# A change to a kernel

A Trainium2 kernel in raw Bass. Each change is traced through the code before it is run; then its result is given, and at the end why.

## The inputs

From the reference program:

~~~python
D_MODEL = 1024
BATCH = 1
SEQ = 512
DEPTH = 1
DEC_BATCH = 8
DEC_SEQ = 1
PAST_LEN = 4096
PAGE_SIZE = 128
HEAD_DIM = 64
N_HEADS_TOTAL = D_MODEL // HEAD_DIM
N_ATT_HEADS = N_HEADS_TOTAL // 2
N_RWKV_HEADS = N_HEADS_TOTAL - N_ATT_HEADS
ATT_WIDTH = N_ATT_HEADS * HEAD_DIM
RWKV_WIDTH = N_RWKV_HEADS * HEAD_DIM
DIL_PATTERNS = ((128, 1), (512, 4), (2048, 16))
MAX_WIN = max(w for w, _ in DIL_PATTERNS)
Q_BLOCK = 128
DECAY_LORA = max(32, int(round(1.8 * D_MODEL ** 0.5 / 32.0)) * 32)
AAA_LORA = max(32, int(round(1.8 * D_MODEL ** 0.5 / 32.0)) * 32)
GATE_LORA = max(32, int(round(0.6 * D_MODEL ** 0.8 / 32.0)) * 32)
D_FF = 256 * int(round(8 * D_MODEL / 3 / 256))
CONV_W = 3
LN_EPS = 1e-5
GN_EPS = 64e-5
ALPHA = (2.0 * DEPTH) ** 0.25
BETA = (8.0 * DEPTH) ** -0.25
RW_SPLITS = (RWKV_WIDTH, 2 * RWKV_WIDTH, 3 * RWKV_WIDTH, 3 * RWKV_WIDTH + DECAY_LORA, 3 * RWKV_WIDTH + DECAY_LORA + AAA_LORA)
IN_COLS = 3 * ATT_WIDTH + RW_COLS
~~~

The reference program's inputs, by name, type and shape:

~~~text
x_prompt: float32 [1, 512, 1024]
x_sample: float32 [8, 1, 1024]
cache_k_win: float32 [1, 8, 2048, 8, 64]
cache_v_win: float32 [1, 8, 2048, 8, 64]
state_shift: float32 [1, 8, 1024]
state_wkv: float32 [1, 8, 8, 64, 64]
state_conv: float32 [1, 8, 2, 2816]
w_in: float32 [1, 1024, 3360]
mu_shift: float32 [1, 1824]
w0: float32 [1, 512]
w_lora_up: float32 [1, 64, 512]
a0: float32 [1, 512]
a_lora_up: float32 [1, 64, 512]
g_lora_up: float32 [1, 160, 512]
k_k: float32 [1, 512]
k_a: float32 [1, 512]
r_k: float32 [1, 8, 64]
gn_w: float32 [1, 512]
gn_b: float32 [1, 512]
w_out: float32 [1, 1024, 1024]
ln1_g: float32 [1, 1024]
ln1_b: float32 [1, 1024]
w_ffn_in: float32 [1, 1024, 5632]
conv_w: float32 [1, 3, 2816]
conv_b: float32 [1, 2816]
w_ffn_out: float32 [1, 2816, 1024]
ln2_g: float32 [1, 1024]
ln2_b: float32 [1, 1024]
~~~

## The kernel

This version passes the check below. Parts that the changes do not touch are left out, as marked.

~~~python
import math
from contextlib import ExitStack
import numpy as np
import concourse.bass as bass
from concourse import mybir
F32 = mybir.dt.float32
F32R = mybir.dt.float32r
ALU = mybir.AluOpType
ACT = mybir.ActivationFunctionType
AX = mybir.AxisListType.X
P = 128
D = 1024
T = 512
B = 8
HD = 64
H = 8
AW = H * HD
KT = D // P
# ... lines 19 to 22 left out
TB = T // P
CC = AW // P
XC = T + 2 * B
XH = XC // 2
TC = T + B
TH = TC // 2
ALPHA = 2.0 ** 0.25
# ... lines 30 to 33 left out
N_ATT = 3 * CC
RW_TILES = [24, 25, 26] + list(range(N_ATT, N_ATT + 3 * CC))
J_RS, J_KS, J_VS = 3, 3 + CC, 3 + 2 * CC
SLOTS = [("r", 0), ("r", J_KS), ("r", J_KS + 1), ("r", J_KS + 2), ("r", J_KS + 3), ("a", 0), ("a", 4), ("a", 8),
# ... lines 38 to 42 left out
IN_ORDER = [i if kind == "a" else RW_TILES[i] for kind, i in SLOTS]
N_IN = len(IN_ORDER)
J_WA, J_G = 0, 1
J_V, J_K, J_KK, J_R = (3 + i * CC for i in range(4))
N_RW = N_IN - N_ATT
# ... lines 48 to 60 left out
NPAR = N_RW + 7 * CC + 4 * KT + 4 * FT + 2 + 4
NSB = 3
NKV = 3
# ... lines 64 to 66 left out
S_TICK = 10
# ... lines 68 to 75 left out
C_KK = C_A0 + CC
C_KA = C_KK + CC
# ... lines 78 to 111 left out
    before, upto = k[:, None] < t[None, :], k[:, None] <= t[None, :]
# ... lines 113 to 133 left out
def layer(nc, a):
    perm = ExitStack()
    def sem(name):
        return perm.enter_context(nc.semaphore(name))
# ... lines 138 to 141 left out
    banks = perm.enter_context(nc.psum_tensor("banks", [P, 8, 512], F32))
# ... lines 143 to 146 left out
    par = sb(perm, "par", [P, NPAR])
# ... lines 148 to 151 left out
    mixa_hi = sb(perm, "mixa_hi", [P, CC, TC], F32R)
    mixa_lo = sb(perm, "mixa_lo", [P, CC, TC], F32R)
# ... lines 154 to 172 left out
    rw = sb(mixer, "rw", [P, N_RW + CC, XC])
# ... lines 174 to 176 left out
    aa = sb(mixer, "aa", [P, CC, XC])
# ... lines 178 to 182 left out
    gath = sb(mixer, "gath", [P, CC, 6, B])
    onemka = sb(mixer, "onemka", [P, CC])
    pa = ExitStack()
    x_hi = sb(pa, "x_hi", [P, KT, XC], F32R)
    x_lo = sb(pa, "x_lo", [P, KT, XC], F32R)
# ... lines 188 to 192 left out
    pre = sb(pa, "pre", [P, 2, XC + 4])
# ... lines 194 to 201 left out
    att = sb(pa, "att", [P, N_ATT, XC])
# ... lines 203 to 219 left out
    sprob = sb(pb2, "sprob", [P, NSB, B * H])
# ... lines 221 to 229 left out
    atok = sb(pb2, "atok", [P, AW])
    ktok = sb(pb2, "ktok", [P, AW])
# ... lines 232 to 275 left out
    x_landed = [sem(f"x_landed{k}") for k in range(KT)]
# ... lines 277 to 286 left out
    const_landed = sem("const_landed")
# ... lines 288 to 291 left out
    x_hi_ready = sem("x_hi_ready")
    x_lo_ready = sem("x_lo_ready")
    in_copied = sem("in_copied")
    rw_ready = sem("rw_ready")
    pre_zero = sem("pre_zero")
# ... lines 297 to 306 left out
    a_mix_hi = sem("a_mix_hi")
# ... lines 308 to 320 left out
    s_pback = sem("s_pback")
    s_prob = sem("s_prob")
    s_pv = sem("s_pv")
    s_sum = sem("s_sum")
    s_mix_hi = sem("s_mix_hi")
# ... lines 326 to 329 left out
    lo_act = sem("lo_act")
# ... lines 331 to 342 left out
    ga_done = sem("ga_done")
# ... lines 344 to 351 left out
    y_rows_ps = sem("y_rows_ps")
# ... lines 353 to 355 left out
    bt_ps = sem("bt_ps")
    bt_done = sem("bt_done")
# ... lines 358 to 382 left out
    o_ps = sem("o_ps")
    z_ready = sem("z_ready")
# ... lines 385 to 389 left out
    gn_o = sem("gn_o")
# ... lines 391 to 396 stand in the diff
    n_root = sem("n_root")
# ... lines 398 to 416 left out
    N_CONST = 9
# ... lines 418 to 420 left out
        def own(signal):
            count[signal.name] = count.get(signal.name, 0) + 1
            engine.wait_ge(signal, count[signal.name])
# ... lines 424 to 431 left out
    def unit_of(x, u):
        return x[:, :, u * P:(u + 1) * P] if u < TB else x[:, :, T + 1:XC:2]
    def mixed(x, u):
# ... lines 435 to 440 stand in the diff
        return 2 + p if n == 0 else (2, 6)[p]
    @block.sync
    def _(sp):
        def weights(s):
            n = KT if s < N_IN else k_tiles(s - N_IN)
            if s >= 2:
                sp.wait_ge(w_hi_ready, s - 1)
                if s - 2 < N_IN:
                    sp.wait_ge(w_lo_ready, s - 1)
                else:
                    sp.wait_ge(w_late_ready, s - 1 - N_IN)
            sp.dma_start(w_raw[:, s % 2, 0:n * P], a["w"][s, :, 0:n * P]).then_inc(w_landed[s % 2], 16)
        def bias(h):
            if h >= 2:
                sp.wait_ge(a_biased, H * (h // 2))
            sp.dma_start(abias[:, h % 2, :], a["abias"][h]).then_inc(b_landed[h % 2], 16)
        def keys_of(b):
            r = b % NKV
            sp.wait_ge(kv_zero, min(b, NKV - 1) + 1)
            if b >= NKV:
                sp.wait_ge(s_red, b - NKV + 1)
            rows = a["ck"][b].rearrange("r h d -> r (h d)")
            o = r * NSB * AW
            sp.dma_start(kv[:, o:o + AW], rows[PAST - P:PAST, :]).then_inc(kv_landed[r], 16)
            sp.dma_start(kv[0:96, o + AW:o + 2 * AW], rows[PAST - 512:PAST - 128:4, :]).then_inc(kv_landed[r], 16)
            sp.dma_start(kv[0:96, o + 2 * AW:o + 3 * AW], rows[0:PAST - 512:16, :]).then_inc(kv_landed[r], 16)
        def new_key(b):
            r = b % NKV
            o = r * NSB * AW
            sp.dma_start(kv[96:97, o + AW:o + 2 * AW], srow[b:b + 1, AW:2 * AW]).then_inc(kv_landed[r], 16)
        def query(b):
            if b >= 2:
                sp.wait_ge(s_prod, b - 1)
            sp.dma_start(qs[:, b % 2, :], a["q_rows"][b:b + 1, :].broadcast_to([P, AW])).then_inc(q_landed[b % 2], 16)
        def values_of(v):
            g, t = divmod(v, NSB)
            if v == 0:
                sp.wait_ge(s_red, B)
            if v >= 2:
                sp.wait_ge(s_pv, v - 1)
            for j in range(4):
                b = 4 * g + j
                rows = a["cv"][b].rearrange("r h d -> r (h d)")
                o = (v % 2) * 4 * AW + j * AW
                if t == 0:
                    sp.dma_start(kv[:, o:o + AW], rows[PAST - P:PAST, :]).then_inc(vs_landed[v % 2], 16)
                elif t == 1:
                    sp.dma_start(kv[0:96, o:o + AW], rows[PAST - 512:PAST - 128:4, :]).then_inc(vs_landed[v % 2], 16)
                    sp.dma_start(kv[96:97, o:o + AW], srow[b:b + 1, 2 * AW:3 * AW]).then_inc(vs_landed[v % 2], 16)
# ... lines 490 to 495 stand in the diff
            sp.dma_start(t[:], a[n]).then_inc(const_landed, 16)
# ... lines 497 to 499 left out
        for s in range(2, N_IN):
# ... lines 501 to 507 left out
            if s == 25:
                sp.wait_ge(in_copied, 2 * v_slots[-1] + 2)
                sp.dma_start(a["att_out"], att[:, CC:3 * CC, :]).then_inc(att_left, 16)
        sp.wait_ge(n_spread, CC)
        sp.dma_start(low_up[:], a["own_head"]).then_inc(own_landed, 16)
        sp.wait_ge(w_hi_ready, N_IN)
        sp.wait_ge(w_lo_ready, N_IN)
        for v in range(2):
            sp.dma_start(swk[64 * v:64 * v + 64], a["swkv"][:, 32 * v:32 * v + 32, :]).then_inc(wkv_landed, 16)
        sp.wait_ge(slot_used, N_IN)
        sp.wait_ge(rw_ready, N_RW)
        sp.wait_ge(qb_done, 4 * CC)
        sp.wait_ge(a_mix_hi, CC)
# ... lines 521 to 523 left out
        keys_of(0)
# ... lines 525 to 528 left out
        query(0)
        new_key(0)
        query(1)
# ... lines 532 to 537 stand in the diff
                if q == 3:
                    continue
                sp.dma_start(svec[64 * v:64 * v + 64, q, :],
                             sixr[q * B:q * B + B, :].rearrange("b (h k) -> b h k", k=HD)).then_inc(sv_landed, 16)
# ... lines 542 to 562 stand in the diff
                         ssa[64 * v:64 * v + 64, 1, :]).then_inc(y_landed, 16)
# ... lines 564 to 572 stand in the diff
        sp.dma_start(a["wkv_out"], st[:, NCH, :]).then_inc(outs, 16)
        for l in range(6, L_FF):
            weights(N_IN + l)
        sp.wait_ge(gn_lo, NGN)
        sp.dma_start(cstate[:, :, :], a["cstate"]).then_inc(c_landed, 16)
        for l in range(L_FF, N_LATE):
            weights(N_IN + l)
        sp.wait_ge(tail_done, FT)
        sp.dma_start(a["conv_out"], tail[:, :, :]).then_inc(outs, 16)
        for half in range(2):
            for c in range(0, KT, 2):
                sp.wait_ge(ln_z, 2 * KT + KT * half + c + 2)
                sp.dma_start(a["y_out"][:, c:c + 2, span(half)], z[:, c:c + 2, span(half)]).then_inc(outs, 16)
        sp.wait_ge(outs, 16 * (3 + KT))
    @block.gpsimd
    def _(pool):
        own = settled(pool)
# ... lines 590 to 596 left out
        pool.memset(pre[:, :, 0:1], 0.0).then_inc(pre_zero, 1)
        own(pre_zero)
        pool.wait_ge(slot_used, N_IN)
        for r in range(NKV):
            pool.memset(kv[96:P, r * NSB * AW:(r + 1) * NSB * AW], 0.0).then_inc(kv_zero, 1)
            own(kv_zero)
        def products(b):
            r = b % NKV
            pool.wait_ge(kv_landed[r], 64 * (b // NKV + 1))
            pool.wait_ge(q_landed[b % 2], 16 * (b // 2 + 1))
            rows = kv[:, r * NSB * AW:(r + 1) * NSB * AW].rearrange("p (t n) -> p t n", t=NSB)
# ... lines 608 to 615 stand in the diff
            return x.unsqueeze(2).broadcast_to([P, 32, HD])
# ... lines 617 to 626 stand in the diff
        step(swt[:, :, :], vals(sval[:, :]), keys(2), ALU.mult)
        step(swk, swk, swt[:, :, :], ALU.add)
        step(swt[:, :, :], swk, keys(0), ALU.mult)
        def gate_parts(u):
# ... lines 631 to 636 left out
            pool.tensor_tensor(unit(gw_gate[:, u % 2, 0, :], u), unit(gsb, u),
                               par[:, C_GW:C_GW + CC].unsqueeze(2).broadcast_to([P, CC, w]), ALU.mult).then_inc(gn_g, 1)
# ... lines 639 to 642 left out
        def odd_low(half, i):
# ... lines 644 to 646 left out
            pool.tensor_tensor(x1_lo[:, x, span(half)], z[:, x, span(half)], x1_hi[:, x, span(half)].bitcast(F32),
                               ALU.subtract).then_inc(ln_lo_odd, 1)
# ... lines 649 to 668 left out
    def _(ac):
        own = settled(ac)
        def w_high(s):
# ... lines 672 to 674 left out
            ac.activation(w_hi[:, s % 2, :], w_raw[:, s % 2, :], ACT.Copy).then_inc(w_hi_ready, 1)
            own(w_hi_ready)
        def late_high(l):
            n, s = k_tiles(l), N_IN + l
            ac.wait_ge(w_landed[s % 2], 16 * (s // 2 + 1))
            if l < 2:
                ac.wait_ge(sw_y, 1)
            elif l < L_FF:
                ac.wait_ge(o_ps, min(4 * (l - 1), 2 * KT))
            elif l < L_FF + RING:
                ac.wait_ge(o_ps, Z_B + 2 * (l - L_FF + 1))
            elif l < L_DOWN + RING:
                ac.wait_ge(late_used, l - RING - L_FF + 1)
            else:
# ... lines 689 to 701 stand in the diff
                ac.wait_ge(half_used, s + 1)
            else:
                ac.wait_ge(slot_used, s + 1)
            lo = half * XH
            if kind == "a":
                if half == 0:
                    ac.wait_ge(x_lo_ready, KT)
                out = att[:, i, lo:lo + XH]
            else:
# ... lines 711 to 713 left out
                if r == 0:
                    ac.wait_ge(pre_zero, 1)
                out = pre[:, r % 2, 1 + lo:1 + lo + XH]
            ac.activation(out, banks[:, (2 * s + half) % 3, 0:XH], ACT.Copy).then_inc(in_copied, 1)
# ... lines 718 to 797 left out
        def rows_copy(i):
            ac.wait_ge(s_rows_ps, i + 1)
            ac.activation(srow[0:B, i * AW:(i + 1) * AW], banks[0:B, 7, :], ACT.Copy).then_inc(s_rows, 1)
            own(s_rows)
# ... lines 802 to 805 left out
        def x0_copy(n):
            for g in range(2):
                ac.wait_ge(x0_ps, 2 * n + g + 1)
                ac.activation(xx[:, 4 * g:4 * g + 4, 0, :],
                              banks[:, 4 * g, 0:256].rearrange("p (h s) -> p h s", h=4), ACT.Copy).then_inc(x0_done, 1)
                own(x0_done)
# ... lines 812 to 816 left out
        def wu_copy(n):
            for g, b in enumerate((3, 6)):
                ac.wait_ge(wu_ps, 2 * n + g + 1)
                ac.activation(nwu[:, 4 * g:4 * g + 4, :], banks[:, b, :].rearrange("p (h v) -> p h v", h=4),
                              ACT.Copy, scale=-1.0).then_inc(wu_done, 1)
                own(wu_done)
        def ny_copy(n):
            ac.wait_ge(ny_ps, n + 1)
            for j, b in enumerate((6, 2)):
                for c in range(CC):
                    x = slice(c * HD, (c + 1) * HD)
                    ins = ac.activation(nv[:, j, x], banks[:, b, x], ACT.Copy, scale=dec[:, c, 2 * n + j:2 * n + j + 1])
                ins.then_inc(nv_done, 1)
                own(nv_done)
            for j, b in enumerate((6, 2)):
                q = 2 * n + j
                ac.activation(yy[:, :, q * CH:(q + 1) * CH],
                              banks[:, b, 256:512].rearrange("p (c t) -> p c t", c=CC), ACT.Copy)\
                    .then_inc(y0_done, 1)
                own(y0_done)
# ... lines 837 to 844 stand in the diff
                own(bt_done)
        ac.wait_ge(ga_done, 1)
        ac.activation(gath[:, :, 1, :], gath[:, :, 1, :], ACT.Exp, scale=-DEC).then_inc(ga_exp, 1)
        own(ga_exp)
        ac.wait_ge(ends_in, 2 * CC)
        ac.activation(dec[:, :, :], dec[:, :, :], ACT.Exp, scale=DEC).then_inc(ends_done, 1)
# ... lines 851 to 860 stand in the diff
        for tb in range(1, TB):
            vt_copy(tb)
        for c in range(CC):
            ac.wait_ge(bo_done, c + 1)
            ac.activation(rw[:, J_V + c, :], rw[:, J_V + c, :], ACT.Identity, bias=col(C_GB + c)).then_inc(vb_done, 1)
            own(vb_done)
# ... lines 867 to 886 stand in the diff
        def gate_copy(u):
            ac.wait_ge(gate_ps, u + 1)
            if u >= 1:
                ac.wait_ge(gn_g, 2 * u)
            w = CC * (P if u < TB else B)
            ac.activation(gsb[:, 0:w], banks[:, 5, 0:w], ACT.Copy).then_inc(gn_gs, 1)
            own(gn_gs)
# ... lines 894 to 907 left out
        def gn_high(u):
# ... lines 909 to 918 stand in the diff
        own(s_mix_hi)
        ac.wait_ge(y_rows_ps, 1)
# ... lines 921 to 927 stand in the diff
        gn_root(0)
        gn_high(0)
        gate_copy(1)
        gn_square(1)
        late_high(3)
# ... lines 933 to 970 left out
        for half in range(2):
# ... lines 972 to 1016 left out
        def l2_shift(half, c):
            ac.wait_ge(ln_n, 2 * KT + KT * half + c + 1)
            ac.activation(z[:, c, span(half)], z[:, c, span(half)], ACT.Identity, bias=col(C_L2B + c)).then_inc(ln_z, 1)
# ... lines 1020 to 1033 left out
    def _(ve):
        own = settled(ve)
        chain = [0]
        def link(ins):
            chain[0] += 1
            ins.then_inc(dve, 1)
            ve.wait_ge(dve, chain[0])
        def tt(out, a0, a1, op):
            return ve.tensor_tensor(out, a0, a1, op)
        def stt(out, a0, s, a1, op0, op1):
            return ve.scalar_tensor_tensor(out, a0, s, a1, op0, op1)
        def w_low(s):
            ve.wait_ge(w_hi_ready, s + 1)
# ... lines 1047 to 1058 stand in the diff
        def shift(s):
            j = SLOTS[s][1]
            r = RW_SEQ.index(j)
            ve.wait_ge(in_copied, 2 * s + 2)
            cur, prev = pre[:, r % 2, 1:1 + XC], pre[:, r % 2, 0:XC]
            out = rw[:, place(j), :]
            link(tt(out, prev, cur, ALU.subtract))
            stt(out, out, col(C_MU + j), cur, ALU.mult, ALU.add).then_inc(rw_ready, 1)
            own(rw_ready)
        def soft(u):
# ... lines 1069 to 1075 left out
            stt(x, banks[:, 6 + u % 2, 0:n], HD ** -0.5, abias[:, h % 2, T - n:T], ALU.mult, ALU.add).then_inc(a_biased, 1)
# ... lines 1077 to 1085 left out
        def mix_lo(c):
            ve.wait_ge(a_mix_hi, c + 1)
            tt(mixa_lo[:, c, 0:T], banks[:, 5, :], mixa_hi[:, c, 0:T].bitcast(F32), ALU.subtract).then_inc(a_mix_lo, 1)
            own(a_mix_lo)
# ... lines 1090 to 1092 left out
        def decay_sums(c):
# ... lines 1094 to 1099 left out
            tt(x, x, refs[:, c, :].unsqueeze(2).broadcast_to([P, NCH, CH + 1]), ALU.subtract).then_inc(ends_in, 1)
# ... lines 1101 to 1104 left out
        def key_norm(c):
# ... lines 1106 to 1109 left out
            tt(kk2, kk2, banks[:, b:b + 2, 0:XH], ALU.mult).then_inc(kk_ap, 1)
# ... lines 1111 to 1113 left out
            link(tt(aa[:, c, :], kk, aa[:, c, :], ALU.mult))
        def transform(c):
            link(stt(yy[:, c, :], rw[:, J_R + c, :], col(C_RK + c), rw[:, J_K + c, :], ALU.mult, ALU.mult))
            ve.wait_ge(edec_done, 2 * c + 2)
            for x, e in ((rw[:, J_KK + c, 0:T], edec[:, 0, :, 0:CH]), (rw[:, J_R + c, 0:T], edec[:, 0, :, 1:CH + 1]),
                         (aa[:, c, 0:T], edec[:, 1, :, 1:CH + 1]), (rw[:, J_K + c, 0:T], edec[:, 1, :, 1:CH + 1])):
                x = x.rearrange("p (n t) -> p n t", t=CH)
# ... lines 1121 to 1131 stand in the diff
            if 3 <= s < 3 + CC:
                decay_sums(s - 3)
            if s == 7:
# ... lines 1135 to 1139 left out
                tt(kbig[:, :].rearrange("p (g t) -> p g t", g=4), knorm[:, :].unsqueeze(1).broadcast_to([P, 4, SUM]),
                   par[:, C_QUAD:C_QUAD + 4].unsqueeze(2).broadcast_to([P, 4, SUM]), ALU.mult).then_inc(n_inv, 1)
                own(n_inv)
                ve.wait_ge(lora_out, 2 * CC)
                ve.tensor_copy(gath[:, :, 1, :], yy[:, :, T + 1:XC:2]).then_inc(ga_done, 1)
# ... lines 1145 to 1148 left out
            k = s - S_TICK
            if 0 <= k < TICKS:
                for p in range(2):
                    soft(2 * k + p)
                for p in range(2):
# ... lines 1154 to 1163 stand in the diff
            hs = slice(4 * g, 4 * g + 4)
            link(tt(lower[:, hs, :, :].rearrange("p (c b) a s -> p b c (a s)", b=2),
                    banks[:, 4 * g:4 * g + 2, 0:256].rearrange("p b (c s) -> p b c s", c=2),
                    causal[:, 2 * CH:4 * CH].unsqueeze(1).unsqueeze(1).broadcast_to([P, 2, 2, 2 * CH]), ALU.mult))
            tt(xx[:, hs, 1, :], eye.unsqueeze(1).broadcast_to([P, 4, CH]), lower[:, hs, 1, :], ALU.subtract)\
# ... lines 1169 to 1236 left out
        def s_score(b):
            r = b % NKV
            ve.wait_ge(s_prod, b + 1)
            ve.tensor_reduce(sscore[:, :, b * H:(b + 1) * H],
                             kv[:, r * NSB * AW:(r + 1) * NSB * AW].rearrange("p (t h d) -> p t h d", t=NSB, d=HD),
                             AX, ALU.add).then_inc(s_red, 1)
            own(s_red)
# ... lines 1244 to 1249 left out
        def s_scaled():
            ve.wait_ge(s_exp, 1)
            link(ve.reciprocal(sstat[:, 2:3], sstat[:, 1:2]))
            ve.tensor_scalar(ssoft, ssoft, sstat[:, 2:3], None, ALU.mult).then_inc(s_prn, 1)
            own(s_prn)
        def own_heads(g):
            ve.wait_ge(own_landed, 16)
            ve.wait_ge(s_pv, NSB * (g + 1))
            tt(sown[:, g, :], banks[:, 7, :], low_up[:, :], ALU.mult).then_inc(s_own, 1)
            own(s_own)
        def state_sum(i):
            if i == 0:
                ve.wait_ge(sw_a, 1)
            else:
                ve.wait_ge(sw_a, 7)
# ... lines 1265 to 1275 stand in the diff
                if n == 0 and l == 1:
                    value_mask(0, 0)
                    value_mask(0, 1)
                if n >= 1 and l == 1:
# ... lines 1280 to 1299 stand in the diff
                for g in range(2):
# ... lines 1301 to 1305 left out
                if l == 3 and n >= 1:
# ... lines 1307 to 1317 stand in the diff
            ve.wait_ge(o_ps, (Z_A, Z_B)[half] + m + 1)
            tt(z[:, m, span(half)], z[:, m, span(half)], banks[:, 2 * (m % 2), 0:TH], ALU.add).then_inc(z_ready, 1)
            own(z_ready)
        def gn_gted(u):
            ve.wait_ge(n_sq, SQ_G + u + 1)
            ve.wait_ge(gn_g, 2 * u + 1)
            tt(unit(gyc, u), unit(banks[:, 4, :], u), unit(gw_gate[:, u % 2, 0, :], u), ALU.mult).then_inc(gn_ya, 1)
# ... lines 1325 to 1332 left out
        def gn_out(u):
            ve.wait_ge(n_spread, SP_G + u + 1)
            link(tt(unit(gyc, u), unit(gyc, u), unit(banks[:, 4, :], u), ALU.mult))
            ve.wait_ge(gn_g, 2 * u + 2)
            tt(unit(gyc, u), unit(gyc, u), unit(gw_gate[:, u % 2, 1, :], u), ALU.add).then_inc(gn_o, 1)
            own(gn_o)
        def gn_low(u):
# ... lines 1340 to 1385 stand in the diff
        gn_gted(4)
# ... lines 1387 to 1402 left out
        def ln_centre(half, i):
            ve.wait_ge(ln_mb, half + 1)
            x = z[:, 2 * i:2 * i + 2, span(half)]
            tt(x, x, across(1), ALU.subtract).then_inc(ln_c, 1)
# ... lines 1407 to 1544 left out
    def _(pe):
        def mm(out, l, r, start=True, stop=True):
            return pe.matmul(out, l, r, start=start, stop=stop)
        def in_product(s, beside):
            pe.wait_ge(w_lo_ready, s + 1)
            for half in range(2):
                g = 2 * s + half
                if g >= 3:
                    pe.wait_ge(in_copied, g - 2)
# ... lines 1554 to 1561 stand in the diff
                    if i < KT - 1:
                        beside(half, i)
                ins.then_inc(slot_used if half else half_used, 1)
        def v_tokens(c):
# ... lines 1566 to 1568 left out
            else:
                pe.wait_ge(a_pt, 2 * (S_VTOK[c] - S_TICK - 2) + 1)
# ... lines 1571 to 1660 left out
        def vt_rows(tb):
            if tb == 0:
                pe.wait_ge(rw_ready, N_RW)
            else:
                pe.wait_ge(vt_done, tb)
            for c in range(CC):
                ins = pe.transpose(banks[:, 6, c * P:(c + 1) * P], rw[:, J_V + c, tb * P:tb * P + P], ident[:, :])
            ins.then_inc(vt_ps, 1)
# ... lines 1669 to 1691 left out
        def decode_back():
            pe.wait_ge(s_prn, 1)
            for t in range(NSB):
                ins = pe.transpose(banks[:, 7, t * B * H:(t + 1) * B * H], ssoft[:, t * P:(t + 1) * P],
                                   ident[0:B * H, 0:B * H])
            ins.then_inc(s_pback, 1)
        def decode_values(v):
            g, t = divmod(v, NSB)
            landed = (4, 8, 16)[v // 2] if v % 2 == 0 else (8, 12, 16)[v // 2]
            pe.wait_ge(s_prob, 1)
            pe.wait_ge(vs_landed[v % 2], 16 * landed)
            if v == NSB:
                pe.wait_ge(s_own, 1)
            for j in range(4):
                ins = mm(banks[32 * j:32 * j + 32, 7, :], sprob[:, t, 32 * g:32 * g + 32],
                         kv[:, (v % 2) * 4 * AW + j * AW:(v % 2) * 4 * AW + (j + 1) * AW], t == 0, t == NSB - 1)
            ins.then_inc(s_pv, 1)
        def decode_sums():
            pe.wait_ge(s_own, 2)
            for g in range(2):
                for c in range(CC):
                    ins = mm(banks[:, 7, c * B + 4 * g:c * B + 4 * g + 4], sown[:, g, c * P:(c + 1) * P],
                             par[:, C_QUAD:C_QUAD + 4])
            ins.then_inc(s_sum, 1)
# ... lines 1716 to 1758 left out
        def start_inverse(n, g):
            pe.wait_ge(xt_done, 2 * n + g + 1)
            for i in range(4):
                for j in range(2):
                    ins = mm(banks[rows(1 - j), 4 * g, i * CH:(i + 1) * CH], xx[rows(j), 4 * g + i, 1, :],
                             level[rows(j), NLEV, :])
            ins.then_inc(x0_ps, 1)
# ... lines 1766 to 1851 left out
        def state_outputs(n):
# ... lines 1853 to 1855 left out
            for j in range(2):
# ... lines 1857 to 1859 left out
                for c in range(CC):
                    for p in range(2):
                        ins = mm(banks[rows(p), 2, c * P + j * CH:c * P + (j + 1) * CH], st[rows(p), q, c * HD:(c + 1) * HD],
                                 rw[rows(p), J_R + c, q * CH:(q + 1) * CH])
            ins.then_inc(yi_ps, 1)
        def to_tokens(n, i):
            if i >= 1:
                pe.wait_ge(bt_done, 3 * n + i)
            elif n == 0:
# ... lines 1869 to 1875 stand in the diff
        pe.wait_ge(in_copied, 2 * N_IN)
        pe.wait_ge(a_biased, UNITS)
        pe.wait_ge(a_pt, UNITS)
        pe.wait_ge(a_mix_hi, CC)
        pe.wait_ge(a_mix_lo, CC)
        inverse_scores(0, 0)
        inverse_scores(0, 1)
# ... lines 1883 to 1893 stand in the diff
                if n >= 1 and l <= 3:
                    (value_side, solved, step_terms)[l - 1](n - 1)
                if n >= 1 and l == 1:
# ... lines 1897 to 1904 stand in the diff
                    value_terms(n - 1)
                if (n, l) == (0, 1):
# ... lines 1907 to 1918 stand in the diff
                    if l == NLEV - 1 and g == 0 and n >= 1:
                        chain_step(2 * n - 1)
                    if l == NLEV - 1 and g == 1:
                        to_tokens(n, 0)
# ... lines 1923 to 1930 stand in the diff
            if n + 1 < TB:
                start_inverse(n + 1, 0)
# ... lines 1933 to 1939 stand in the diff
        def parts(out, l, c0, count, hi, lo, cols, first, last, beside=None):
            wh, wl = w_at(l)
            for k in range(count):
                c = slice((c0 + k) * P, (c0 + k + 1) * P)
                xh, xl = hi(k)[:, cols], lo(k)[:, cols]
                mm(out, wh[:, c], xh, first and k == 0, False)
                mm(out, wh[:, c], xl, False, False)
                ins = mm(out, wl[:, c], xh, False, last and k == count - 1)
# ... lines 1948 to 1961 stand in the diff
            if half == 0:
                pe.wait_ge(gn_lo, TB - 1)
                pe.wait_ge(z_ready, Z_A + (0 if m < 2 else m - 1))
            else:
                pe.wait_ge(gn_lo, NGN)
                pe.wait_ge(z_ready, Z_A + KT - 1 + m if m < 2 else Z_B + m - 1)
            parts(banks[:, 2 * (m % 2), 0:TH], L_RW + m // 2, CC * (m % 2), CC, lambda k: mixb_hi[:, k, :],
                  lambda k: mixb_lo[:, k, :], span(half), True, True).then_inc(o_ps, 1)
        def gate(u):
            if u == 0:
                pe.wait_ge(lo_act, 2)
# ... lines 1973 to 1998 left out
        def gn_spread(u):
# ... lines 2000 to 2004 left out
            for c in range(CC):
# ... lines 2006 to 2054 stand in the diff
            for g in range(4):
                ins = mm(banks[32 * g:32 * g + 32, at[0], at[1]:at[1] + Q], ones32[:, :], x[:, g * Q:(g + 1) * Q], first, last)
            return ins
        def spread(b, src):
            for g in range(4):
                ins = mm(banks[:, b, g * Q:(g + 1) * Q], lsel[:, g, :], src)
            return ins
        def ln_sum(half, c):
            pe.wait_ge(z_ready, (Z_A, Z_B)[half] + c + 1)
# ... lines 2064 to 2221 left out
        for half in range(2):
# ... lines 2223 to 2238 left out
def kernel(**inputs):
# ... lines 2240 to 2263 left out
    arrays.update(
        x=channel_major(np.concatenate([xp, pairs])),
        xc=channel_major(np.concatenate([xp, xs])),
        x_last=np.concatenate([xp[-1:], xs]),
        w=slots,
        par=np.concatenate(rows).T,
# ... lines 2270 to 2300 left out
~~~

## The check

Each version is built for the chip and then run in the instruction-level simulator with its race detector on. The run must end, and the outputs must be finite and agree with the reference within bounds. A version can fail by a data race, a semaphore race, a deadlock, NaN or inf, wrong values, a read of memory that it has not written, or a refusal by the build. The simulator fills memory that was never written with NaN and refuses most reads of bytes that still belong to an earlier tile.

## Change 1, to the kernel above

~~~diff
--- before.py
+++ after.py
@@ -391,6 +391,7 @@
     gn_hi = sem("gn_hi")
     gn_lo = sem("gn_lo")
     z_landed = sem("z_landed")
+    zb_landed = sem("zb_landed")
     c_landed = sem("c_landed")
     n_sq = sem("n_sq")
     n_sum = sem("n_sum")
@@ -435,6 +436,8 @@
         return x[:, :, u * P:(u + 1) * P] if u < TB else x[:, :, T:TC]
     def span(half):
         return slice(half * TH, (half + 1) * TH)
+    def attn_part(t):
+        return 2 * (t // 4) + t % 2, t // 2 % 2
     def post_bank(n, p):
         return 2 + p if n == 0 else (3, 6)[p]
     def value_bank(n, p):
@@ -490,6 +493,11 @@
                 else:
                     sp.dma_start(kv[0:96, o:o + AW], rows[0:PAST - 512:16, :]).then_inc(vs_landed[v % 2], 16)
         weights(0)
+        for half in range(2):
+            for q in range(KT // 2):
+                x = slice(half * XH, (half + 1) * XH)
+                sp.dma_start(att[:, 2 * q:2 * q + 2, x], a["x"][:, 2 * q:2 * q + 2, x])\
+                    .then_inc(x_landed[4 * half + q], 16)
         weights(1)
         for n, t in (("par", par), ("ident", ident), ("low_up", low_up), ("ksel", ksel), ("centre", centre),
                      ("ones32", ones32), ("hsel", hsel), ("level", level), ("causal", causal)):
@@ -532,6 +540,7 @@
         for b in range(1, NKV):
             keys_of(b)
             new_key(b)
+        query(2)
         sp.wait_ge(ga_row, 1)
         for v in range(2):
             for q in range(6):
@@ -542,21 +551,19 @@
             sp.dma_start(sval[64 * v:64 * v + 64, :],
                          sixr[3 * B:4 * B, :].rearrange("b (h k) -> b h k", k=HD)[:, :, 32 * v:32 * v + 32])\
                 .then_inc(sv_landed, 16)
-        for b in range(2, B):
+        for b in range(NKV, B):
             query(b)
-            if b + 1 < B:
-                keys_of(b + 1)
-                new_key(b + 1)
+            keys_of(b)
+            new_key(b)
         sp.wait_ge(att_left, 16)
         sp.dma_start(gate_up[:], a["gate_up"]).then_inc(gate_landed, 16)
         sp.dma_start(gsel[:], a["gsel"]).then_inc(sel_landed, 16)
         sp.dma_start(lsel[:], a["lsel"]).then_inc(sel_landed, 16)
-        for v in range(4):
-            values_of(v)
+        values_of(0)
+        values_of(1)
         sp.wait_ge(sw_a, 6)
         for v in range(2):
             sp.dma_start(a["swkv_out"][:, 32 * v:32 * v + 32, :], swk[64 * v:64 * v + 64]).then_inc(state_left, 16)
-        values_of(4)
         sp.wait_ge(sw_y, 1)
         for v in range(2):
             sp.dma_start(yrow[:, :].rearrange("b (h k) -> b h k", k=HD)[:, :, 32 * v:32 * v + 32],
@@ -564,9 +571,12 @@
         sp.wait_ge(state_left, 32)
         weights(N_IN)
         weights(N_IN + 1)
-        values_of(5)
-        sp.wait_ge(bt_ps, 3 * TB)
-        sp.dma_start(z[:, :, :], a["xc"]).then_inc(z_landed, 16)
+        for v in range(2, 6):
+            values_of(v)
+        sp.wait_ge(bt_ps, 3 * TB - 2)
+        sp.dma_start(z[:, 0:CC, :], a["xc"][:, 0:CC, :]).then_inc(z_landed, 16)
+        sp.wait_ge(bt_ps, 3 * TB - 1)
+        sp.dma_start(z[:, CC:KT, :], a["xc"][:, CC:KT, :]).then_inc(zb_landed, 16)
         for l in range(2, 6):
             weights(N_IN + l)
         sp.wait_ge(st_done, NCH)
@@ -608,8 +618,6 @@
             pool.tensor_tensor(rows, rows, qs[:, b % 2, :].unsqueeze(1).broadcast_to([P, NSB, AW]), ALU.mult)\
                 .then_inc(s_prod, 1)
             own(s_prod)
-        for b in range(B):
-            products(b)
         def keys(q):
             return svec[:, q, :].unsqueeze(1).broadcast_to([P, 32, HD])
         def vals(x):
@@ -617,10 +625,14 @@
         def step(out, a0, a1, op):
             pool.tensor_tensor(out, a0, a1, op).then_inc(sw_a, 1)
             own(sw_a)
+        for b in range(NKV):
+            products(b)
         pool.wait_ge(wkv_landed, 32)
         pool.wait_ge(sv_landed, 12 * 16)
         step(swt[:, :, :], swk, keys(4), ALU.mult)
         step(swk, swk, keys(1), ALU.mult)
+        for b in range(NKV, B):
+            products(b)
         pool.wait_ge(sw_sa, 1)
         step(swt[:, :, :], vals(ssa[:, 0, :]), keys(5), ALU.mult)
         step(swk, swk, swt[:, :, :], ALU.subtract)
@@ -689,13 +701,15 @@
                 ac.wait_ge(late_used, 2 * FT + l - RING - L_DOWN + 1)
             ac.activation(w_at(l)[0][:, 0:n * P], w_raw[:, s % 2, 0:n * P], ACT.Copy).then_inc(w_hi_ready, 1)
             own(w_hi_ready)
-        for k in range(KT):
-            ac.dma_start(att[:, k, :], a["x"][:, k, :]).then_inc(x_landed[k], 16)
+        ac.wait_ge(pre_zero, 1)
+        ac.activation(pre[:, 1, 0:1], pre[:, 1, 0:1], ACT.Copy)
         w_high(0)
-        for k in range(KT):
-            ac.wait_ge(x_landed[k], 16)
-            ac.activation(x_hi[:, k, :], att[:, k, :], ACT.Copy).then_inc(x_hi_ready, 1)
-            own(x_hi_ready)
+        for half in range(2):
+            for q in range(KT // 2):
+                x, t = slice(half * XH, (half + 1) * XH), slice(2 * q, 2 * q + 2)
+                ac.wait_ge(x_landed[4 * half + q], 16)
+                ac.activation(x_hi[:, t, x], att[:, t, x], ACT.Copy).then_inc(x_hi_ready, 1)
+                own(x_hi_ready)
         def evac(s, half):
             kind, i = SLOTS[s]
             if half == 0:
@@ -837,8 +851,8 @@
         def token_copy(n):
             for i in range(3):
                 ac.wait_ge(bt_ps, 3 * n + i + 1)
-                if i < 2:
-                    ac.activation((atok if i == 0 else ktok)[:, :], banks[:, 6, :], ACT.Copy).then_inc(bt_done, 1)
+                if i != 1:
+                    ac.activation((atok if i else ktok)[:, :], banks[:, 6, :], ACT.Copy).then_inc(bt_done, 1)
                 else:
                     ac.activation(rhs2[:, :, 0:HD], banks[:, 6, :].rearrange("p (h k) -> p h k", h=H), ACT.Copy)\
                         .then_inc(bt_done, 1)
@@ -851,10 +865,11 @@
         own(ends_done)
         ac.wait_ge(slot_used, N_IN)
         ac.wait_ge(a_mix_lo, CC)
-        for i in range(3):
-            rows_copy(i)
+        rows_copy(0)
+        x0_copy(0)
+        rows_copy(1)
         vt_copy(0)
-        x0_copy(0)
+        rows_copy(2)
         ac.wait_ge(ga_ps, 1)
         ac.activation(sixr[:, :], banks[0:6 * B, 7, :], ACT.Copy).then_inc(ga_row, 1)
         own(ga_row)
@@ -867,20 +882,24 @@
         ac.wait_ge(att_left, 16)
         for n in range(TB):
             if n >= 1:
+                if n == TB - 1:
+                    ac.wait_ge(s_pback, 1)
+                    ac.activation(sprob[:, :, :], banks[:, 7, 0:NSB * B * H].rearrange("p (t n) -> p t n", t=NSB),
+                                  ACT.Copy).then_inc(s_prob, 1)
+                    own(s_prob)
                 b1_copy(n - 1)
                 wu_copy(n - 1)
+                if n == TB - 1:
+                    ac.activation(rw[:, J_G:J_G + 2, :], rw[:, J_G:J_G + 2, :], ACT.Sigmoid).then_inc(lo_act, 1)
+                    own(lo_act)
                 if n == 2:
                     ac.wait_ge(s_max, 1)
                     ac.activation(ssoft, ssoft, ACT.Exp, bias=sstat[:, 0:1], accum_out=sstat[:, 1:2]).then_inc(s_exp, 1)
                     own(s_exp)
-                    ac.wait_ge(s_pback, 1)
-                    ac.activation(sprob[:, :, :], banks[:, 7, 0:NSB * B * H].rearrange("p (t n) -> p t n", t=NSB),
-                                  ACT.Copy).then_inc(s_prob, 1)
-                    own(s_prob)
+                ny_copy(n - 1)
                 if n == TB - 1:
-                    ac.activation(rw[:, J_G:J_G + 2, :], rw[:, J_G:J_G + 2, :], ACT.Sigmoid).then_inc(lo_act, 1)
-                    own(lo_act)
-                ny_copy(n - 1)
+                    late_high(0)
+                    late_high(1)
             token_copy(n)
             if n + 1 < TB:
                 x0_copy(n + 1)
@@ -909,10 +928,9 @@
             ac.wait_ge(gn_o, u + 1)
             ac.activation(mixed(mixb_hi, u), unit(gyc, u), ACT.Copy).then_inc(gn_hi, 1)
             own(gn_hi)
-        late_high(0)
-        late_high(1)
         b1_copy(TB - 1)
         wu_copy(TB - 1)
+        gate_copy(0)
         ac.wait_ge(s_sum, 1)
         ac.activation(mixa_hi[:, :, T:TC], banks[:, 7, 0:CC * B].rearrange("p (c b) -> p c b", c=CC), ACT.Copy)\
             .then_inc(s_mix_hi, 1)
@@ -921,7 +939,6 @@
         ac.activation(yy[:, :, T + 1:XC:2], banks[:, 7, CC * B:2 * CC * B].rearrange("p (c b) -> p c b", c=CC), ACT.Copy)\
             .then_inc(y_dec, 1)
         own(y_dec)
-        gate_copy(0)
         gn_square(0)
         ny_copy(TB - 1)
         late_high(2)
@@ -1047,12 +1064,12 @@
             tt(w_lo[:, s % 2, :], w_raw[:, s % 2, :], w_hi[:, s % 2, :].bitcast(F32), ALU.subtract).then_inc(w_lo_ready, 1)
             own(w_lo_ready)
         w_low(0)
-        for k in range(KT):
-            ve.wait_ge(x_hi_ready, k + 1)
-            tt(x_lo[:, k, :], att[:, k, :], x_hi[:, k, :].bitcast(F32), ALU.subtract).then_inc(x_lo_ready, 1)
-            own(x_lo_ready)
-        ve.wait_ge(const_landed, 16 * N_CONST)
-        link(ve.tensor_scalar(onemka[:, :], par[:, C_KA:C_KA + CC], -1.0, 1.0, ALU.mult, ALU.add))
+        for half in range(2):
+            for q in range(KT // 2):
+                x, t = slice(half * XH, (half + 1) * XH), slice(2 * q, 2 * q + 2)
+                ve.wait_ge(x_hi_ready, 4 * half + q + 1)
+                tt(x_lo[:, t, x], att[:, t, x], x_hi[:, t, x].bitcast(F32), ALU.subtract).then_inc(x_lo_ready, 1)
+                own(x_lo_ready)
         link(ve.memset(ones, 1.0))
         link(ve.memset(kbig[:, 0:NCH * (CH + 1):CH + 1], 0.0))
         link(ve.memset(cum[:, :, :, 0:1], 0.0))
@@ -1121,11 +1138,14 @@
                 tt(x, x, e, ALU.mult).then_inc(qb_done, 1)
                 own(qb_done)
         for s in range(N_IN + 1):
-            if s >= 1 and SLOTS[s - 1][0] == "r":
+            if s == 1:
+                ve.wait_ge(const_landed, 16 * N_CONST)
+                link(ve.tensor_scalar(onemka[:, :], par[:, C_KA:C_KA + CC], -1.0, 1.0, ALU.mult, ALU.add))
+            if 1 <= s < N_IN and SLOTS[s - 1][0] == "r":
                 shift(s - 1)
             if s + 1 < N_IN:
                 w_low(s + 1)
-            if s >= S_TICK + TB + 1 and (s - S_TICK - 1) % TB == 0:
+            if S_TICK + TB + 1 <= s < N_IN and (s - S_TICK - 1) % TB == 0:
                 mix_lo((s - S_TICK - 1) // TB - 1)
             if 2 <= s < 2 + CC:
                 key_in(s - 2)
@@ -1154,10 +1174,6 @@
                     scale(2 * k + p)
             if s in S_SHAPE:
                 transform(S_SHAPE.index(s))
-        for q, src in ((0, rw[:, J_R:J_R + CC]), (2, rw[:, J_K:J_K + CC]), (3, rw[:, J_V:J_V + CC]),
-                       (4, rw[:, J_KK:J_KK + CC]), (5, aa)):
-            ve.tensor_copy(gath[:, :, q, :], src[:, :, T + 1:XC:2]).then_inc(ga_done, 1)
-            own(ga_done)
         eye = level[:, NLEV, :]
         def inverse_start(n, g):
             ve.wait_ge(sc_ps, 2 * n + g + 1)
@@ -1265,11 +1281,16 @@
             ve.tensor_reduce(ssa[:, i, :], swt[:, :, :], AX, ALU.add).then_inc(sw_y if i else sw_sa, 1)
             own(sw_y if i else sw_sa)
         ve.wait_ge(slot_used, N_IN)
-        ve.wait_ge(a_mix_hi, CC)
+        mix_lo(CC - 1)
         ve.wait_ge(ends_done, 1)
         inverse_start(0, 0)
         inverse_start(0, 1)
+        shift(N_IN - 1)
         key_masks(0)
+        for q, src in ((0, rw[:, J_R:J_R + CC]), (2, rw[:, J_K:J_K + CC]), (3, rw[:, J_V:J_V + CC]),
+                       (4, rw[:, J_KK:J_KK + CC]), (5, aa)):
+            ve.tensor_copy(gath[:, :, q, :], src[:, :, T + 1:XC:2]).then_inc(ga_done, 1)
+            own(ga_done)
         for n in range(TB):
             for l in range(1, NLEV):
                 halves(n, l)
@@ -1280,20 +1301,19 @@
                     key_masks(n)
                 if n >= 1 and l in (2, 3):
                     value_mask(n, l - 2)
-                if n == 0 and l >= 4:
-                    s_score(l - 4)
+                if (n, l) == (0, 5):
+                    s_score(0)
                 if n == 1:
-                    s_score(l + 1)
+                    s_score(l)
                 if (n, l) == (2, 1):
-                    s_score(B - 1)
-                if (n, l) == (2, 2):
+                    state_sum(0)
+                if n == 2 and l in (2, 3):
+                    s_score(l + 4)
+                if (n, l) == (2, 4):
                     s_shifted()
-                    state_sum(0)
-                if (n, l) == (2, 3):
-                    s_scaled()
-                if (n, l) == (3, 2):
+                if (n, l) == (3, 1):
                     state_sum(1)
-                if (n, l) == (3, 3):
+                if (n, l) == (3, 4):
                     own_heads(0)
                 if l == 5 and n >= 1:
                     chain_state(2 * n - 1)
@@ -1307,11 +1327,14 @@
                     transitions(n - 1)
                 if l == 4 and n >= 1:
                     chain_state(2 * n - 2)
+                if (n, l) == (2, 4):
+                    s_scaled()
             if n >= 1:
                 add_y(n - 1)
-        def attn_sum(m, half):
-            ve.wait_ge(o_ps, 2 * m + half + 1)
-            stt(z[:, m, span(half)], z[:, m, span(half)], ALPHA, banks[:, half, 0:TH], ALU.mult, ALU.add)\
+        def attn_sum(t):
+            m, half = attn_part(t)
+            ve.wait_ge(o_ps, t + 1)
+            stt(z[:, m, span(half)], z[:, m, span(half)], ALPHA, banks[:, t % 2, 0:TH], ALU.mult, ALU.add)\
                 .then_inc(z_ready, 1)
             own(z_ready)
         def rwkv_sum(half, m):
@@ -1340,46 +1363,47 @@
             ve.wait_ge(gn_hi, u + 1)
             tt(mixed(mixb_lo, u), unit(gyc, u), mixed(mixb_hi, u).bitcast(F32), ALU.subtract).then_inc(gn_lo, 1)
             own(gn_lo)
+        ve.wait_ge(z_landed, 16)
+        attn_sum(0)
         own_heads(1)
-        ve.wait_ge(z_landed, 16)
-        attn_sum(0, 0)
+        attn_sum(1)
         ve.wait_ge(s_mix_hi, 1)
         tt(mixa_lo[:, :, T:TC], banks[:, 7, 0:CC * B].rearrange("p (c b) -> p c b", c=CC),
            mixa_hi[:, :, T:TC].bitcast(F32), ALU.subtract).then_inc(s_mix_lo, 1)
         own(s_mix_lo)
-        attn_sum(0, 1)
         transitions(TB - 1)
-        attn_sum(1, 0)
-        attn_sum(1, 1)
+        attn_sum(2)
+        attn_sum(3)
         gn_gted(0)
-        attn_sum(2, 0)
+        attn_sum(4)
         chain_state(NCH - 2)
         gn_recip(0)
-        attn_sum(2, 1)
+        attn_sum(5)
         chain_state(NCH - 1)
         add_y(TB - 1)
         gn_out(0)
         gn_low(0)
-        attn_sum(3, 0)
-        attn_sum(3, 1)
+        attn_sum(6)
+        attn_sum(7)
         gn_gted(1)
-        attn_sum(4, 0)
+        ve.wait_ge(zb_landed, 16)
+        attn_sum(8)
         gn_recip(1)
-        attn_sum(4, 1)
+        attn_sum(9)
         gn_out(1)
         gn_low(1)
-        attn_sum(5, 0)
+        attn_sum(10)
         gn_gted(2)
-        attn_sum(5, 1)
+        attn_sum(11)
         gn_recip(2)
-        attn_sum(6, 0)
+        attn_sum(12)
         gn_out(2)
         gn_low(2)
-        attn_sum(6, 1)
+        attn_sum(13)
         gn_gted(3)
-        attn_sum(7, 0)
+        attn_sum(14)
         gn_recip(3)
-        attn_sum(7, 1)
+        attn_sum(15)
         gn_out(3)
         gn_low(3)
         rwkv_sum(0, 0)
@@ -1554,8 +1578,8 @@
                 out, cols = banks[:, g % 3, 0:XH], slice(half * XH, (half + 1) * XH)
                 for i in range(KT):
                     wh, wl = (w[:, s % 2, i * P:(i + 1) * P] for w in (w_hi, w_lo))
-                    if g == 0:
-                        pe.wait_ge(x_lo_ready, i + 1)
+                    if g < 2 and i % 2 == 0:
+                        pe.wait_ge(x_lo_ready, 4 * g + i // 2 + 1)
                     mm(out, wh, x_hi[:, i, cols], i == 0, False)
                     mm(out, wh, x_lo[:, i, cols], False, False)
                     ins = mm(out, wl, x_hi[:, i, cols], False, i == KT - 1)
@@ -1869,7 +1893,7 @@
                 pe.wait_ge(vt_done, TB)
             else:
                 pe.wait_ge(y0_done, 2 * n - 1)
-            x = (aa[:, 0:CC, :], rw[:, J_K:J_K + CC, :], rw[:, J_KK:J_KK + CC, :])[i]
+            x = (rw[:, J_K:J_K + CC, :], rw[:, J_KK:J_KK + CC, :], aa[:, 0:CC, :])[i]
             for c in range(CC):
                 ins = pe.transpose(banks[:, 6, c * P:(c + 1) * P], x[:, c, n * P:n * P + P], ident[:, :])
             ins.then_inc(bt_ps, 1)
@@ -1883,11 +1907,10 @@
         key_scores(0)
         token_rows(0)
         start_inverse(0, 0)
+        start_inverse(0, 1)
         token_rows(1)
-        start_inverse(0, 1)
         vt_rows(0)
         token_rows(2)
-        vt_rows(1)
         for n in range(TB):
             for l in range(1, NLEV):
                 half_products(n, l)
@@ -1897,8 +1920,6 @@
                     key_scores(n)
                 if n >= 1 and l in (2, 3):
                     value_scores(n, l - 2)
-                if (n, l) == (2, 4):
-                    decode_back()
                 if n >= 1 and l == 4:
                     if n >= 2:
                         chain_step(2 * n - 2)
@@ -1907,12 +1928,14 @@
                     value_scores(0, 0)
                     value_scores(0, 1)
                     gathered()
-                if (n, l) in ((0, 2), (0, 3)):
-                    vt_rows(l)
-                if (n, l) == (2, 5):
-                    decode_values(0)
-                if n == 3 and l != 3:
-                    decode_values((1, 2, 0, 3, 4)[l - 1])
+                    vt_rows(1)
+                if (n, l) == (0, 2):
+                    vt_rows(2)
+                    vt_rows(3)
+                if n == 3 and l <= 3:
+                    decode_values(l - 1)
+                if (n, l) == (3, 5):
+                    decode_values(3)
                 for g in range(2):
                     if l == NLEV - 1 and n + 1 < TB:
                         inverse_scores(n + 1, g)
@@ -1923,8 +1946,10 @@
                     full_products(n, l, g)
                 if n == 0 and l >= 2:
                     bonus(l - 2)
-                if (n, l) == (2, 1):
+                if (n, l) == (2, 3):
                     decode_scores()
+                if (n, l) == (2, 5):
+                    decode_back()
             to_tokens(n, 1)
             if n >= 1:
                 state_outputs(n - 1)
@@ -1933,7 +1958,6 @@
             to_tokens(n, 2)
             if n + 1 < TB:
                 start_inverse(n + 1, 1)
-        decode_values(NKV + 2)
         pe.wait_ge(d_done, 2 * (NLEV - 1) * TB)
         pe.wait_ge(st_done, NCH - 2)
         pe.wait_ge(yi_done, TB - 1)
@@ -1948,14 +1972,14 @@
                 if beside and k < count - 1:
                     beside(k)
             return ins
-        def attn_out(m, half):
-            n = 2 * m + half
+        def attn_out(t):
+            m, half = attn_part(t)
             pe.wait_ge(w_late_ready, m // 2 + 1)
-            if n >= 2:
-                pe.wait_ge(z_ready, n - 1)
-            if n == 1:
+            if t >= 2:
+                pe.wait_ge(z_ready, t - 1)
+            if t == 2:
                 pe.wait_ge(s_mix_lo, 1)
-            parts(banks[:, half, 0:TH], m // 2, CC * (m % 2), CC, lambda k: mixa_hi[:, k, :], lambda k: mixa_lo[:, k, :],
+            parts(banks[:, t % 2, 0:TH], m // 2, CC * (m % 2), CC, lambda k: mixa_hi[:, k, :], lambda k: mixa_lo[:, k, :],
                   span(half), True, True).then_inc(o_ps, 1)
         def rwkv_out(half, m):
             pe.wait_ge(w_late_ready, L_RW + m // 2 + 1)
@@ -2006,49 +2030,51 @@
                 ins = mm(banks[:, 4, c * w:(c + 1) * w], gsel[:, c, :], grs[:, 0:w])
             ins.then_inc(n_spread, 1)
         value_side(TB - 1)
-        decode_sums()
-        attn_out(0, 0)
+        decode_values(4)
+        attn_out(0)
         solved(TB - 1)
-        attn_out(0, 1)
+        decode_values(5)
+        attn_out(1)
         gate(0)
         step_terms(TB - 1)
+        decode_sums()
         pe.wait_ge(y_landed, 32)
         for c in range(CC):
             ins = pe.transpose(banks[:, 7, CC * B + c * B:CC * B + (c + 1) * B], yrow[:, c * P:(c + 1) * P],
                                ident[0:B, 0:B])
         ins.then_inc(y_rows_ps, 1)
-        attn_out(1, 0)
-        attn_out(1, 1)
+        attn_out(2)
+        attn_out(3)
         gn_centre(0)
         value_terms(TB - 1)
-        attn_out(2, 0)
+        attn_out(4)
         chain_step(NCH - 2)
         gn_var(0)
-        attn_out(2, 1)
+        attn_out(5)
         chain_step(NCH - 1)
         state_outputs(TB - 1)
         gn_spread(0)
-        attn_out(3, 0)
+        attn_out(6)
         gate(1)
-        attn_out(3, 1)
+        attn_out(7)
         gn_centre(1)
-        attn_out(4, 0)
+        attn_out(8)
         gn_var(1)
-        attn_out(4, 1)
+        attn_out(9)
         gn_spread(1)
         gate(2)
-        attn_out(5, 0)
+        attn_out(10)
         gn_centre(2)
-        attn_out(5, 1)
+        attn_out(11)
         gn_var(2)
-        attn_out(6, 0)
+        attn_out(12)
         gn_spread(2)
         gate(3)
-        attn_out(6, 1)
+        attn_out(13)
         gn_centre(3)
-        attn_out(7, 0)
+        attn_out(14)
         gn_var(3)
-        attn_out(7, 1)
+        attn_out(15)
         gn_spread(3)
         gate(4)
         def chunk_sums(at, x, first, last):
~~~

### Trace

1. Hunks in order.
- `zb_landed` and `attn_part(t)` are new.
- SP now loads `att` in column halves and tile pairs, on `x_landed[4*half+q]`.
- `query(2)` moves ahead of the `ga_row` wait, and keys and queries run for b = 3..7.
- `values_of(2..5)` follow `weights(N_IN+1)`. The `z` load splits on `bt_ps` 10 and 11.
- Pool splits the products 3 + 5 around two state steps.
- ACT gets a dummy activation on `pre[:, 1, 0:1]`, eight paired x_hi copies, swapped `token_copy` targets, a new copy order, and earlier `sprob`, `late_high(0/1)` and `gate_copy(0)`.
- DVE gets paired x_lo, a later `onemka`, and moved `mix_lo(3)`, `shift(N_IN-1)`, `gath`, scores and sums. `attn_sum` takes t.
- PE gets new x waits, a new `to_tokens` order, and moved `vt_rows`, decode work, `attn_out(t)` and `decode_sums`.

2. Input load. XC = 528, XH = 264. (half, q) = (0,0) writes tiles 0,1 and signals `x_landed[0]`; (1,3) signals `x_landed[7]`. ACT increments `x_hi_ready` to 4*half+q+1, and DVE waits on the same number. PE, with g = 0, i = 0 waits 1, and i = 6 waits 4; g = 1 waits 5..8. Each pair covers tiles i and i+1. The total stays 8 = KT, so evac's `x_lo_ready, KT` keeps its meaning.

3. Dummy activation. Does a reader meet an unwritten byte? `ac.wait_ge(pre_zero, 1)` follows the pool memset of `pre[:, :, 0:1]`. The write carries no increment, but DVE reads column 0 after `in_copied`, raised by later ACT instructions. The ScalarE queue is strict FIFO by the Trainium skill's TensorE page, and earlier code relies on a last-only increment in `ny_copy`. Many semaphored ACT instructions lie between.

4. DVE input loop. N_IN = 12 + 15 = 27. `onemka` and the const wait come at s = 1, before `shift(0)` reads `par`. mix_lo at s = 15, 19, 23 gives c = 0..2; s = 27 is excluded, and `mix_lo(CC - 1)` replaces it after `slot_used`. PE's `a_mix_lo, CC` comes before `inverse_scores`, so DVE supplies it first. `shift(26)` now follows `inverse_start(0, 1)`; `vt_rows(0)` waits `rw_ready, N_RW`. Whether `key_scores(0)` needs tile 26 lies in omitted lines.

5. First copies. PE issues token_rows(0), start_inverse(0,0), (0,1), token_rows(1), vt_rows(0), token_rows(2). ACT takes rows 0, x0 for both g, rows 1, vt 0, rows 2. The orders match with no cycle.

6. Keys. products(0..2) need `query(2)`, which waits s_prod 1, before `ga_row`: available. Pool then waits `sv_landed` 192, fed by ga_row and `gathered()` on PE. DVE `s_score(0)` is at (0,5), 1..5 at n = 1, 6 and 7 at (2,2) and (2,3): eight in order. keys_of(3) waits s_red 1, and query(7) waits s_prod 6. `state_sum(0)` at (2,1) waits sw_a 1, which pool reaches before products(3). Pool's `sw_sa` wait after products(7) is met by DVE in (2,1). state_sum(1) waits 7, the last step. This chain moves.

7. Decode softmax. PE `decode_scores` ends (2,3) after s_score(7). DVE shifts at (2,4); ACT exp precedes ny_copy(1); s_scaled is at the end of (2,4); PE decode_back is at the end of (2,5); ACT `sprob` is at the start of n = 3; decode_values(0) is at (3,1). Could ACT, held on s_max, block DVE before (2,4)? Only if `transitions(1)` at (2,3) waits for ny_copy; its lines are left out. chain_state(2) comes after s_shifted, so it does not close a cycle.

8. Values. v = 0..2 at (3,1..3), own_heads(0) at (3,4) waits s_pv 3, v = 3 at (3,5) waits s_own 1. SP values_of(5) waits s_pv 4, then z waits bt_ps 10, 11. Landed counts are slot 0: 4, 8, 16 and slot 1: 8, 12, 16, as before. ACT late_high(0) needs weights(N_IN), which needs sw_y and state_left, neither blocked.

9. Token order. i = 0 is J_K to `ktok`, 1 is J_KK to `rhs2`, 2 is aa to `atok`: source and target agree. The split z load depends on an overlay whose allocation is omitted.

10. attn_part. t = 0..3 gives (0,0), (1,0), (0,1), (1,1); t = 15 gives (7,1). All 16 pairs appear once. Banks are t%2 on both sides, and t >= 2 waits z_ready t-1. Weight l serves t = 4l..4l+3, matching `4 * (l - 1)`. TH = 260, so half 0 never reads decode columns 512..519, and `s_mix_lo` at t = 2 covers the first half 1. t = 8 is the first with m = 4, after `zb_landed`.

11. What else did the old `s_mix_lo` wait order? Formerly PE ran decode_sums, attn_out(0,0), solved, attn_out(0,1) with `pe.wait_ge(s_mix_lo, 1)`, and only then the yrow transposes into bank 7. Now the order is attn_out(1), gate(0), step_terms, `decode_sums()`, `pe.wait_ge(y_landed, 32)`, then transposes to `banks[:, 7, CC * B + c * B:...]`; the s_mix_lo wait comes after, in attn_out(2).

12. Who uses bank 7 then? After s_sum, ACT reads `banks[:, 7, 0:CC * B]` into mixa_hi, and DVE reads the same columns for mixa_lo. PE writes columns 32..63 of bank 7. Does y_landed order them? It comes from SP after sw_y, raised by state_sum(1) at (3,1), long before s_sum. No. gate_copy(0) on ACT precedes the s_sum wait and gives nothing. So a TensorE write and ScalarE/VectorE reads meet in one bank and the same partitions with no ordering.

13. Does disjointness of columns help? The Trainium skill's PSUM page says any two engines on one bank and quadrant at once collide, disjoint columns included, and asks for a guard by bank. Columns 0..31 against 32..63 overlap in no byte, so only a bank-level check sees it. A second pair appears: ACT's y_dec read of bank 7 waits only y_rows_ps, while DVE may still read bank 7 for mixa_lo; read against read collides too.

14. Weighing. Deadlock counts closed where visible; the overlay, `transitions` and atok consumers stay unseen. The bank 7 overlap is near certain in time, since the transposes follow decode_sums directly once y_landed is long met. Values would stay right in the simulator, so the expected report is a PSUM bank conflict; a pass is possible if ordering is judged by bytes only.

Verdict before the run: it fails with a data race (chance of passing: 36 in 100).

### Result

The version failed with a data race.

~~~text
PsumBankConflict: PSUM bank conflict (core 0): Activation READ(banks) and the earlier PE WRITE(banks) both use PSUM bank 7, partitions 0-31, and nothing orders them: the earlier instruction is PE instruction #3450 and engine Activation is only synchronized with PE instructions through #3446.
Prior Instruction I-8674 :  PE Matmult out=[dt.float32@banks_set+3640:[[4096, 128], [1, 8]]] in=[dt.float32@ident_set:[[128, 8], [1, 8]], dt.float32@yrow_set+384:[[512, 8], [1, 128]]] start_tensor_calc=True stop_tensor_calc=True is_transpose=True tile_size=(32, 128) tile_position=(0, 0)  update:S[y_rows_ps]++1
Current Instruction I-1744 : ACT Activation wait:S[s_sum]>=1 out=[dt.float32r@mixa_hi_set+512:[[2080, 128], [520, 4], [1, 8]]] in=[dt.float32@banks_set+3584:[[4096, 128], [1, 32]], 0, 1, 0] func=ActivationFunctionType.Copy  update:S[s_mix_hi]++1
~~~

## Trying a fix

Step 12 found it. PE #3450 (I-8674), the c = 3 transpose at banks offset 3640, writes bank 7 columns 56..63; Activation I-1744 reads columns 0..31 from 3584, synchronized by s_sum only through #3446. The transposes need s_mix_lo first, which also covers step 13's second pair.

~~~diff
--- before.py
+++ after.py
@@ -2039,4 +2039,5 @@
         step_terms(TB - 1)
         decode_sums()
+        pe.wait_ge(s_mix_lo, 1)
         pe.wait_ge(y_landed, 32)
         for c in range(CC):
~~~

DVE raises s_mix_lo after its own bank 7 read, which follows s_mix_hi and hence the Activation read, so both precede the transposes and the y_dec read. DVE needs only attn_out(0), attn_out(1) and decode_sums, and Activation needs gate(0), all issued earlier on PE, so no visible cycle arises. The main risk is a second fault in the moved tail work or the z overlay, partly in lines left out. Chance of passing: 80 in 100.

The patched version passed the check.

The run confirms that the wait closes the conflict and that no deadlock or second fault follows in the simulator; the patched version was not run on a chip. It cures the fault and gives up only overlap of the transposes with the bank 7 reads. The forecast's "DVE needs only" is false: `own_heads(1)` also needs `decode_values(5)`, likewise issued earlier. Moving `attn_out(2)` ahead of the transposes would also serve, since it holds the same wait.

## Why change 1 failed

The rule goes by bank and quadrant, not by byte: the Trainium skill's PSUM page states it, and the check applies it. Before the change, `attn_out(0, 1)` stood between `decode_sums()` and the transposes and waited for `s_mix_lo` at n == 1. The change moved that wait behind them. On a chip, overlap would raise `PSUM_COLLISION` and could corrupt the read, by the same page; not run.

The trace in hindsight. The verdict was right. Steps 11 to 13 decided it, by asking what the old `s_mix_lo` wait had also ordered. Step 1 is false in one clause: it calls the `sprob` copy earlier, but the change moves it from n == 2 to the start of n == TB - 1, which is later. Step 7 places it correctly, and the verdict does not rest on it. The result settles the doubt of step 14: ordering is judged by bank. The message does not name the second pair of step 13; the added wait closes it too, since `y_rows_ps` then follows `s_mix_lo`. Steps 4, 7 and 9 rested partly on left-out lines (`key_scores`, `transitions`, the overlay under `z`); the patched version, which keeps those lines, shows no failure there in the simulator.

To carry over. When a wait moves to a later call on a PE queue, list every PSUM access that the wait had ordered, on PE and on the engines that wait for PE, and check each against any other engine's read or write of the same bank and quadrant, even at disjoint columns.
